# A change to a kernel

A Trainium2 kernel in Tile for eight cores. Each change is traced through the code before it is run; then its result is given, and at the end why.

## The inputs

From the reference program:

~~~python
D_MODEL = 1024
BATCH = 1
SEQ = 256
DEPTH = 2
N_A_LAYERS = DEPTH // 2
N_B_LAYERS = DEPTH - N_A_LAYERS
PLE_DIM = 256
NORM_EPS = 1e-6
GDN_HEADS = 8
GDN_HEAD_DIM = 128
GDN_KEY_DIM = GDN_HEADS * GDN_HEAD_DIM
GDN_VALUE_DIM = GDN_HEADS * GDN_HEAD_DIM
GDN_CONV = 4
GDN_CHUNK = 64
GDN_QKV_DIM = 2 * GDN_KEY_DIM + GDN_VALUE_DIM
GDN_IN_DIM = GDN_QKV_DIM + GDN_VALUE_DIM + 2 * GDN_HEADS
SB_Q_HEADS = 16
SB_KV_HEADS = 4
SB_GROUP = SB_Q_HEADS // SB_KV_HEADS
SB_HEAD_DIM = 64
SB_BLOCK = 128
MOE_GROUPS = 4
MOE_EXPERTS_PER_GROUP = 8
MOE_N_EXPERTS = MOE_GROUPS * MOE_EXPERTS_PER_GROUP
MOE_TOP_K = 2
MOE_D_EXPERT = 256
kernel_name = "yoco_gdn_stickbreak_hmoe"
~~~

The reference program's inputs, by name, type and shape, before any split over the cores:

~~~text
x: bfloat16 [1, 256, 1024]
p: bfloat16 [2, 1, 256, 256]
attn_norm: bfloat16 [2, 1024]
moe_norm: bfloat16 [2, 1024]
ple_norm: bfloat16 [2, 1024]
gdn_w_in: bfloat16 [1, 1024, 4112]
gdn_conv: bfloat16 [1, 4, 3072]
gdn_a_log: bfloat16 [1, 8]
gdn_dt_bias: bfloat16 [1, 8]
gdn_o_norm: bfloat16 [1, 128]
gdn_w_out: bfloat16 [1, 1024, 1024]
kv_norm: bfloat16 [1024]
w_kv: bfloat16 [1024, 512]
sb_w_q: bfloat16 [1, 1024, 1024]
sb_w_out: bfloat16 [1, 1024, 1024]
moe_w_group: bfloat16 [2, 1024, 4]
moe_b_group: bfloat16 [2, 4]
moe_w_expert: bfloat16 [2, 1024, 32]
moe_b_expert: bfloat16 [2, 32]
moe_w_gate: bfloat16 [2, 4, 8, 1024, 256]
moe_w_up: bfloat16 [2, 4, 8, 1024, 256]
moe_w_down: bfloat16 [2, 4, 8, 256, 1024]
ple_w_gate: bfloat16 [2, 1024, 1024]
ple_w_proj: bfloat16 [2, 256, 1024]
final_norm: bfloat16 [1024]
~~~

## The kernel

This version passes the check below. Parts that the changes do not touch are left out, as marked.

~~~python
import math
import concourse.bass as bass
from concourse import mybir
from concourse.masks import make_identity
BF = mybir.dt.bfloat16
HF = mybir.dt.float16
F32 = mybir.dt.float32
I32 = mybir.dt.int32
AF = mybir.ActivationFunctionType
OP = mybir.AluOpType
AX = mybir.AxisListType
ET = mybir.EngineType
ALL = ("core_a", "core_b", "hbm")
GROUPS = [list(range(8))]
EPS = 1e-6
NEG = -30000.0
PAY = 130
SHIFT = 512.0
SLOTS = 32
def input_shard_spec():
    moe = (None, ("core_a", "core_b"), "hbm", None, None)
    col = (None, None, ALL)
    return {
        "moe_w_gate": moe,
        "moe_w_up": moe,
# ... lines 26 to 37 left out
def kernel(tc, ins, outs):
    nc = tc.nc
    V, S, G, T, SY = nc.vector, nc.scalar, nc.gpsimd, nc.tensor, nc.sync
# ... lines 41 to 46 left out
    ):
        o_all = [A.tile([128, 8, 128], HF, name=f"o_all{a}", tag=f"hT{a}", bufs=3) for a in range(2)]
        gd_pool = tc.sbuf_pool(name="gd", bufs=1)
        D = gd_pool.__enter__()
        def bank(dt=F32):
            n = 512 if dt == F32 else 1024
            return PS.tile([128, n], dt, name="bank", tag="bank", bufs=6)
        def acc_bank():
            return PS.tile([128, 512], F32, name="acc", tag="acc", bufs=2)
        x_sb = D.tile([128, 2, 1024], BF, name="x_sb")
# ... lines 57 to 60 left out
        sm1 = D.tile([8, 128], BF, name="sm1")
        S.dma_start(out=sm1[:], in_=ins["attn_norm"][0].rearrange("(k p) -> k p", p=128))
        w_in = D.tile([128, 4, 8, 128], BF, name="w_in")
        w_ab16 = D.tile([128, 8, 16], BF, name="w_ab16")
        S.dma_start(out=w_ab16[:], in_=wiv[:, :, 4096:4112])
        sc2 = D.tile([128, 2], BF, name="sc2")
        S.dma_start(out=sc2[:, 0:1], in_=ins["gdn_a_log"][0:1, :].broadcast_to([128, 1]))
        S.dma_start(out=sc2[:, 1:2], in_=ins["gdn_dt_bias"][0:1, :].broadcast_to([128, 1]))
        S.preload_act_table_set("natural_log_exp_and_others")
        pid = SY.partition_id()
        def load_in(s):
            SY.dma_start(out=w_in[:, s, :, :], in_=wiv[:, :, bass.ds(pid * 128 + s * 1024, 128)])
        load_in(1)
        smc = D.tile([12, 128], BF, name="smc")
# ... lines 75 to 81 left out
        def rows(ap):
            return ap.rearrange("(p k) n -> p k n", k=8)
        w_gu = [W.tile([128, 4, 8, 2, 256], BF, name=f"w_gu{l}") for l in range(2)]
        w_d = [W.tile([128, 4, 2, 1024], BF, name=f"w_d{l}") for l in range(2)]
        gu1_next = [0]
        def load_gu1(n):
            while n:
                m_, k = divmod(gu1_next[0], 8)
                j, i = divmod(m_, 2)
                w = min(n, 8 - k)
                SY.dma_start(
                    out=w_gu[1][:, j, k : k + w, i, :],
                    in_=rows(ins[("moe_w_gate", "moe_w_up")[i]][1, 0, j])[:, k : k + w, :],
                )
                gu1_next[0] += w
                n -= w
        def load_gu(l, js, parts=(0, 1)):
            for j in js:
                for i in parts:
                    SY.dma_start(
                        out=w_gu[l][:, j, :, i, :],
                        in_=rows(ins[("moe_w_gate", "moe_w_up")[i]][l, 0, j]),
                    )
        load_gu(0, (0,))
        sm2 = A.tile([4, 128], BF, name="sm2")
        SY.dma_start(out=sm2[0:2, :], in_=ins["moe_norm"][:, :])
        SY.dma_start(out=sm2[2:4, :], in_=ins["ple_norm"][:, :])
        onc = D.tile([128, 1], BF, name="onc")
        SY.dma_start(out=onc[:], in_=ins["gdn_o_norm"][0:1, :].rearrange("o p -> p o"))
        load_gu(0, (1,))
        gk = A.tile([128, 2, 8], BF, name="gk")
        SY.dma_start(out=gk[:, 0, :], in_=ins["attn_norm"][1].rearrange("(p k) -> p k", k=8))
        SY.dma_start(out=gk[:, 1, :], in_=ins["kv_norm"].rearrange("(p k) -> p k", k=8))
        wrg = [W.tile([128, 8, 4], BF, name=f"wrg{l}") for l in range(2)]
        wre = [W.tile([128, 8, 32], BF, name=f"wre{l}") for l in range(2)]
        wr = [W.tile([128, 8, 36], BF, name=f"wr{l}") for l in range(2)]
        b_r = A.tile([1, 2, 36], BF, name="b_r")
        fn_b = A.tile([128, 128], BF, name="fn_b")
        def load_router(l):
            SY.dma_start(out=wrg[l][:], in_=rows(ins["moe_w_group"][l]))
            SY.dma_start(out=wre[l][:], in_=rows(ins["moe_w_expert"][l]))
        def merge_router(l):
            V.tensor_copy(out=wr[l][:, :, 0:4], in_=wrg[l][:])
            V.tensor_copy(out=wr[l][:, :, 4:36], in_=wre[l][:])
# ... lines 126 to 129 left out
        w_go = W.tile([128, 8, 128], BF, name="w_go")
        SY.dma_start(out=w_go[:], in_=rows(ins["gdn_w_out"][0]))
        p_sb = A.tile([128, 2, 2, 256], BF, name="p_sb")
        w_pg = [W.tile([128, 8, 128], BF, name=f"w_pg{l}") for l in range(2)]
        w_pp = [W.tile([128, 2, 128], BF, name=f"w_pp{l}") for l in range(2)]
        w_q = W.tile([128, 8, 128], BF, name="w_q")
        w_kv = W.tile([128, 8, 2, 64], BF, name="w_kv")
        w_so = W.tile([128, 8, 128], BF, name="w_so")
        gate_t = A.tile([1, 16], F32, name="gate_t")
        ngate = [0]
        def gate(ap):
            i = ngate[0]
            ngate[0] += 1
            SY.dma_start(out=gate_t[0:1, i : i + 1], in_=ap)
        def load_d(l, fs):
            for f in fs:
                for j in range(4):
                    SY.dma_start(
                        out=w_d[l][:, j, f], in_=ins["moe_w_down"][l, 0, j, f * 128 : f * 128 + 128, :]
                    )
        def load_p(l):
            SY.dma_start(out=p_sb[:, l], in_=ins["p"][l, 0].rearrange("(a p) d -> p a d", p=128))
            SY.dma_start(out=w_pp[l][:], in_=ins["ple_w_proj"][l].rearrange("(k p) n -> p k n", p=128))
        def load_ple(l):
            SY.dma_start(out=w_pg[l][:], in_=rows(ins["ple_w_gate"][l]))
        def load_kv(i):
            kvv = rows(ins["w_kv"])
            pid2 = SY.snap((pid // 2) * 64)
            SY.dma_start(out=w_kv[:, :, i, :], in_=kvv[:, :, bass.ds(pid2 + 256 * i, 64)])
        load_gu(0, (3,))
        load_p(0)
        warm = A.tile([128, 512], HF, name="warm")
        V.memset(warm[:], 0.0)
        idf = A.tile([128, 128], F32, name="idf")
        make_identity(nc, idf[:])
        ones_f = A.tile([128, 128], F32, name="ones_f")
        V.memset(ones_f[:], 1.0)
        ones_h = A.tile([128, 128], HF, name="ones_h")
        V.memset(ones_h[:], 1.0)
        zeros_h = A.tile([128, 128], HF, name="zeros_h")
        V.memset(zeros_h[:], 0.0)
        idb = A.tile([128, 128], BF, name="idb")
        V.tensor_copy(out=idb[:], in_=idf[:])
        idh = A.tile([128, 128], HF, name="idh")
        V.tensor_copy(out=idh[:], in_=idf[:])
        mhalf = A.tile([128, 2], F32, name="mhalf")
        V.memset(mhalf[:], -0.5)
        half = A.tile([128, 2], F32, name="half")
        V.memset(half[:], 0.5)
        onest = A.tile([128, 1], F32, name="onest")
        V.memset(onest[:], 1.0)
        m3_up = A.tile([128, 384], HF, name="m3_up")
        m3_incl = D.tile([128, 384], HF, name="m3_incl")
        m3_out = D.tile([128, 384], HF, name="m3_out")
        m2_in = D.tile([128, 256], HF, name="m2_in")
        m_lo = D.tile([128, 128], HF, name="m_lo")
        for t in (m3_up, m3_incl, m3_out):
            V.memset(t[:, 128:256], 0.0)
        ones_b = A.tile([128, 128], BF, name="ones_b")
        V.memset(ones_b[:], 1.0)
        negones_h = A.tile([128, 128], HF, name="negones_h")
        V.memset(negones_h[:], -1.0)
        pid_v = V.partition_id()
        def select(dst, src, cmp, fill, cm, step, base=0):
            G.affine_select(
                out=dst,
                in_=src,
                pattern=[[step, 128]],
                compare_op=cmp,
                fill=fill,
                base=base,
                channel_multiplier=cm,
            )
        u_incl_f = D.tile([128, 128], F32, name="u_incl_f")
        select(u_incl_f[:], ones_f[:], OP.is_ge, 0.0, -1, 1)
        pre = {}
        for n in "qkv":
            pre[n] = D.tile([128, 259], HF, name="pre_" + n)
            G.memset(pre[n][:, 0:3], 0.0)
        bd_a = D.tile([128, 8, 16], HF, name="bd_a")
        bd_b = D.tile([128, 8, 16], HF, name="bd_b")
# ... lines 211 to 231 left out
        m_lo2 = D.tile([128, 128], HF, name="m_lo2")
        V.tensor_scalar(out=m_lo2[:], in0=m_lo[:], scalar1=NEG, scalar2=None, op0=OP.add)
        def evac(i, out_, in_):
            if i % 2 == 0:
                S.copy(out=out_, in_=in_)
            else:
                V.tensor_copy(out=out_, in_=in_)
        def dummy(n, w=512, dst=None):
            p = bank() if dst is None else dst
            for _ in range(n):
                T.matmul(p[:, 0:w], lhsT=warm[:, 0:128], rhs=warm[:, 0:w], start=True, stop=True)
        def row_bcast(dst_psum, col):
            for a in range(2):
                T.matmul(
                    dst_psum[:, a * 128 : a * 128 + 128],
                    lhsT=col[:, a : a + 1].broadcast_to([128, 128]),
                    rhs=idf[:],
                    is_transpose=True,
                    start=True,
                    stop=True,
                )
        dummy(5)
        ss0 = D.tile([128, 2], F32, name="ss0")
        junk = D.tile([128, 2, 1024], BF, name="junk")
# ... lines 256 to 264 left out
        S.activation(out=junk[:, 1], in_=x_sb[:, 1, :], func=AF.Square, accum_out=ss0[:, 1:2])
        psx = [bank(BF) for _ in range(4)]
        where = {0: (0, 0), 1: (0, 1), 2: (1, 0), 3: (1, 1), 4: (2, 0), 5: (2, 1), 6: (3, 0), 7: (3, 1)}
        ps = bank(BF)
        T.transpose(ps[:, 0:8], sm1[:], idb[0:8, 0:8])
        g0 = D.tile([128, 8], F32, name="g0")
# ... lines 271 to 277 left out
        ms0 = D.tile([128, 2], F32, name="ms0")
        rstd0 = D.tile([128, 2], F32, name="rstd0")
        xT = D.tile([128, 8, 256], HF, name="xT")
        def x_out(k):
            b_, i_ = where[k]
            src = psx[b_][:, i_ * 256 : i_ * 256 + 256]
            if b_ != 2:
                V.tensor_scalar(out=xT[:, k, :], in0=src, scalar1=g0[:, k : k + 1], scalar2=None, op0=OP.mult)
            else:
                S.activation(out=xT[:, k, :], in_=src, func=AF.Copy, scale=g0[:, k : k + 1])
        for k in (0, 1, 4, 2):
            x_out(k)
# ... lines 290 to 293 left out
        scf = D.tile([128, 2], F32, name="scf")
# ... lines 295 to 313 left out
        rrow0 = D.tile([128, 256], F32, name="rrow0")
        pj = {}
        def proj(s, ks=range(8)):
            if s not in pj:
                pj[s] = bank()
            for k in ks:
                T.matmul(pj[s][:, 0:256], lhsT=w_in[:, s, k, :], rhs=xT[:, k, :], start=k == 0, stop=k == 7)
        def proj_out(s, n):
            V.tensor_tensor(out=pre[n][:, 3:259], in0=pj[s][:, 0:256], in1=rrow0[:], op=OP.mult)
        ps = bank(BF)
        T.transpose(ps[:, 0:12], smc[:], idb[0:12, 0:12])
        gc = D.tile([128, 12], F32, name="gc")
        proj(1)
        nea = D.tile([128, 1], F32, name="nea")
        S.activation(out=nea[:], in_=scf[:, 0:1], func=AF.Exp)
        S.copy(out=rrow0[:], in_=prr[:, 0:256])
        pabv = pab[:, 0:32].rearrange("p (t i) -> p t i", i=16)
        u = D.tile([128, 2, 2], F32, name="u")
# ... lines 332 to 344 left out
        au = D.tile([128, 2], F32, name="au")
        S.activation(out=au[:], in_=u[:, 0, :], func=AF.Abs)
        S.activation(out=au[:], in_=au[:], func=AF.Exp, scale=-1.0)
        lu = D.tile([128, 2], F32, name="lu")
        S.activation(out=lu[:], in_=au[:], func=AF.Ln, bias=onest[:], scale=1.0)
        S.preload_act_table_set("exp_and_others")
        bi = D.tile([128, 2], F32, name="bi")
        S.activation(out=bi[:], in_=u[:, 1, :], func=AF.Exp)
        dg = D.tile([128, 12, 128], HF, name="dg")
        def diag(e, s, js=range(4)):
            for j in js:
                i = 4 * s + j
                e.tensor_scalar(out=dg[:, i, :], in0=idh[:], scalar1=gc[:, i : i + 1], scalar2=None, op0=OP.mult)
        def conv_fm(s, n):
            p = bank()
            for j in range(4):
                T.matmul(
                    p[:, 0:256], lhsT=dg[:, s * 4 + j, :], rhs=pre[n][:, j : j + 256], start=j == 0, stop=j == 3
                )
            return p
        def silu_th(p, name):
            th = D.tile([128, 256], F32, name=name + "_th")
            S.activation(out=th[:], in_=p[:, 0:256], func=AF.Tanh, scale=0.5)
            return th
        def silu_mul(th, p, name, dt):
            y = D.tile([128, 256], dt, name=name)
            V.scalar_tensor_tensor(out=y[:], in0=th[:], scalar=1.0, in1=p[:, 0:256], op0=OP.add, op1=OP.mult)
            return y
        diag(V, 1)
        diag(G, 2)
        proj_out(1, "k")
        sp = D.tile([128, 2], F32, name="sp")
        V.scalar_tensor_tensor(out=sp[:], in0=u[:, 0, :], scalar=0.0, in1=lu[:], op0=OP.max, op1=OP.add)
        gst = D.tile([128, 2], F32, name="gst")
# ... lines 379 to 387 left out
        cols = D.tile([128, 2, 2], F32, name="cols")
# ... lines 389 to 391 left out
        ksq = D.tile([128, 256], BF, name="ksq")
        V.tensor_copy(out=cols[:, 0, :], in_=pg[:, 0:2])
        V.tensor_scalar(out=cols[:, 1, :], in0=pg[:, 0:2], scalar1=-1.0, scalar2=None, op0=OP.mult)
        S.activation(out=ksq[:], in_=k2[:], func=AF.Square)
        V.tensor_scalar(out=bi[:], in0=bi[:], scalar1=-1.0, scalar2=-1.0, op0=OP.mult, op1=OP.add)
        def rowmat(dst, cs, masks):
            if masks is not None:
                T.matmul(dst, lhsT=idh[:], rhs=masks, start=True, stop=False)
            for i, c in enumerate(cs):
                T.matmul(
                    dst[:, i * 128 : i * 128 + 128],
                    lhsT=c.broadcast_to([128, 128]),
                    rhs=idf[:],
                    is_transpose=True,
                    start=False,
                    stop=i == len(cs) - 1,
                )
# ... lines 409 to 414 left out
        e_in = D.tile([128, 2, 128], F32, name="e_in")
# ... lines 416 to 419 left out
        e_out = D.tile([128, 384], F32, name="e_out")
# ... lines 421 to 425 left out
        s2 = D.tile([128, 2], F32, name="s2")
# ... lines 427 to 429 left out
        kn = D.tile([128, 2], F32, name="kn")
        V.tensor_scalar(out=kn[:], in0=psk[:, 0:2], scalar1=4 * EPS, scalar2=None, op0=OP.add)
        V.reciprocal(out=s2[:], in_=s2[:])
        kq = D.tile([128, 2], F32, name="kq")
        G.tensor_tensor(out=kq[:], in0=kn[:], in1=half[:], op=OP.pow)
        B = D.tile([128, 2, 2, 128], HF, name="B")
        T1 = D.tile([128, 2, 128], HF, name="T1")
# ... lines 437 to 449 left out
        u_strict = A.tile([128, 128], HF, name="u_strict")
        u_rank = A.tile([128, 128], HF, name="u_rank")
        select(u_strict[:], ones_h[:], OP.is_gt, 0.0, -1, 1)
        nl_incl = A.tile([128, 128], HF, name="nl_incl")
        select(nl_incl[:], negones_h[:], OP.is_ge, 0.0, 1, -1)
        iota_s = A.tile([128, 8, SLOTS], F32, name="iota_s")
# ... lines 456 to 462 left out
        B2 = D.tile([128, 2, 2, 128], HF, name="B2")
# ... lines 464 to 469 left out
        S.activation(out=e_out[:, 0:128], in_=pe_o[:, 0:128], func=AF.Exp, bias=cols[:, 0, 0:1])
        S.activation(out=e_out[:, 128:384], in_=pe_o[:, 128:384], func=AF.Exp, bias=cols[:, 0, 1:2])
        rs = D.tile([128, 2], F32, name="rs")
        V.scalar_tensor_tensor(out=rs[:], in0=kq[:], scalar=-0.5, in1=s2[:], op0=OP.mult, op1=OP.mult)
        B4 = D.tile([128, 2, 3, 128], HF, name="B4")
# ... lines 475 to 485 left out
        def conv_v(a):
            for j in range(4):
                T.matmul(
                    pv[:, a * 128 : a * 128 + 128],
                    lhsT=pre["v"][:, a * 128 + j : a * 128 + j + 128],
                    rhs=dg[:, 8 + j, :],
                    start=j == 0,
                    stop=j == 3,
                )
        C = D.tile([128, 2, 128], HF, name="C")
        YR = D.tile([128, 3, 128], HF, name="YR")
        eo = [e_out[:, i * 128 : i * 128 + 128] for i in range(3)]
        pgi = [pgk[:, i * 128 : i * 128 + 128] for i in range(3)]
        def l_out(dst, i):
            b = int(i > 0)
            V.scalar_tensor_tensor(
                out=dst, in0=pgi[i], scalar=s2[:, b : b + 1], in1=eo[i], op0=OP.mult, op1=OP.mult
            )
        l_out(C[:, 0], 0)
        l_out(C[:, 1], 2)
        B8 = D.tile([128, 2, 2, 128], HF, name="B8")
# ... lines 507 to 516 left out
        pvr = D.tile([128, 256], F32, name="pvr")
        for a in range(2):
            S.activation(
                out=pvr[:, a * 128 : a * 128 + 128],
                in_=pv[:, a * 128 : a * 128 + 128],
                func=AF.Copy,
                scale=rs[:, a : a + 1],
            )
        proj(0, range(2, 4))
        pe_a = bank()
        ea = D.tile([128, 384], F32, name="ea")
# ... lines 528 to 536 left out
        TT = D.tile([128, 2, 128], HF, name="TT")
# ... lines 538 to 545 left out
        E1 = D.tile([128, 2, 2, 128], HF, name="E1")
        Y1 = D.tile([128, 384], HF, name="Y1")
        p1 = [bank() for _ in range(2)]
        py = bank()
        for b in range(2):
            T.matmul(p1[b][:, 0:128], lhsT=TT[:, b], rhs=C[:, b], start=True, stop=True)
            T.matmul(p1[b][:, 128:256], lhsT=C[:, b], rhs=TT[:, b], start=True, stop=True)
            evac(b, E1[:, b].rearrange("p i c -> p (i c)"), p1[b][:, 0:256])
        ysl = [slice(0, 128), slice(128, 384)]
        T.matmul(py[:, ysl[0]], lhsT=TT[:, 0], rhs=YR[:, 0], start=True, stop=True)
        T.matmul(
            py[:, ysl[1]], lhsT=TT[:, 1], rhs=YR[:, 1:3].rearrange("p i c -> p (i c)"), start=True, stop=True
        )
        S.copy(out=Y1[:], in_=py[:, 0:384])
        def apply(py, e, y):
            for b in range(2):
                T.matmul(py[:, ysl[b]], lhsT=idh[:], rhs=y[:, ysl[b]], start=True, stop=False)
                T.matmul(py[:, ysl[b]], lhsT=e[b], rhs=y[:, ysl[b]], start=False, stop=True)
        pz_ = acc_bank()
        def z_half(a):
            for k in range(8):
                T.matmul(
                    pz_[:, a * 128 : a * 128 + 128],
                    lhsT=xT[:, k, a * 128 : a * 128 + 128],
                    rhs=w_in[:, 3, k, :],
                    start=k == 0,
                    stop=k == 7,
                )
        E2 = D.tile([128, 2, 2, 128], HF, name="E2")
        Y2 = D.tile([128, 384], HF, name="Y2")
        S.activation(out=ea[:, 0:256], in_=pe_a[:, 0:256], func=AF.Exp, bias=cols[:, 1, 0:1])
        S.activation(out=ea[:, 256:384], in_=pe_a[:, 256:384], func=AF.Exp, bias=cols[:, 1, 1:2])
        p1 = [bank() for _ in range(2)]
        py = bank()
        pq = pj[0][:, 256:512]
        for j in range(4):
# ... lines 582 to 586 left out
        q_th = silu_th(pq, "q2")
        apply(py, [E1[:, b, 1] for b in range(2)], Y1)
        S.copy(out=Y2[:], in_=py[:, 0:384])
        z_half(0)
        r0h = D.tile([128, 2], F32, name="r0h")
        V.tensor_scalar(out=r0h[:], in0=rstd0[:], scalar1=0.5, scalar2=None, op0=OP.mult)
        ms4 = D.tile([128, 2], F32, name="ms4")
        V.tensor_scalar(out=ms4[:], in0=ms0[:], scalar1=4.0, scalar2=None, op0=OP.mult)
        q2 = silu_mul(q_th, pq, "q2", HF)
        E4 = D.tile([128, 2, 128], HF, name="E4")
        Y3 = D.tile([128, 384], HF, name="Y3")
        p1 = bank()
        py = bank()
        for b in range(2):
            T.matmul(p1[:, b * 128 : b * 128 + 128], lhsT=E2[:, b, 0], rhs=E2[:, b, 1], start=True, stop=True)
        z_half(1)
        V.tensor_copy(out=E4[:].rearrange("p b c -> p (b c)"), in_=p1[:, 0:256])
        zth = D.tile([128, 256], F32, name="zth")
        for a in range(2):
            sl = slice(a * 128, a * 128 + 128)
            S.activation(out=zth[:, sl], in_=pz_[:, sl], func=AF.Tanh, scale=r0h[:, a : a + 1])
        apply(py, [E2[:, b, 1] for b in range(2)], Y2)
        S.copy(out=Y3[:], in_=py[:, 0:384])
        pgq = bank()
        T.matmul(pgq[:, 0:256], lhsT=k2[:, 0:128], rhs=q2[:], start=True, stop=True)
        T.matmul(pgq[:, 256:384], lhsT=k2[:, 128:256], rhs=q2[:, 128:256], start=True, stop=True)
        qsq = D.tile([128, 256], BF, name="qsq")
        S.activation(out=qsq[:], in_=q2[:], func=AF.Square, scale=math.sqrt(128 * EPS))
        at = D.tile([128, 384], HF, name="at")
        V.tensor_tensor(out=at[:], in0=pgq[:, 0:384], in1=ea[:], op=OP.mult)
        zg = D.tile([128, 256], F32, name="zg")
        S.preload_act_table_set("natural_log_exp_and_others")
        X = D.tile([128, 384], HF, name="X")
        py = bank()
        apply(py, [E4[:, b] for b in range(2)], Y3)
        V.tensor_copy(out=X[:], in_=py[:, 0:384])
        V.scalar_tensor_tensor(out=zg[:], in0=zth[:], scalar=1.0, in1=pz_[:, 0:256], op0=OP.add, op1=OP.mult)
        pqe = bank()
# ... lines 625 to 628 left out
        qe = D.tile([128, 2], F32, name="qe")
# ... lines 630 to 635 left out
        MT = D.tile([128, 128], HF, name="MT")
# ... lines 637 to 641 left out
        so = D.tile([128, 2], F32, name="so")
        ro = D.tile([128, 2], F32, name="ro")
        on = D.tile([128, 256], HF, name="on")
        o_pay = [A.tile([128, 128], HF, name=f"o_pay{a}") for a in range(2)]
        pot = [bank(HF) for _ in range(2)]
        def out_sq(a):
            S.activation(
                out=junk[:, 0, a * 128 : a * 128 + 128],
                in_=po[a][:, 0:128],
                func=AF.Square,
                scale=math.sqrt(1.0 / 128),
                accum_out=so[:, a : a + 1],
            )
            S.activation(
                out=ro[:, a : a + 1], in_=so[:, a : a + 1], func=AF.Ln, scale=ms4[:, a : a + 1], bias=qe[:, a : a + 1]
            )
            S.activation(out=ro[:, a : a + 1], in_=ro[:, a : a + 1], func=AF.Exp, scale=-0.5)
        onf = D.tile([128, 1], F32, name="onf")
        V.tensor_copy(out=onf[:], in_=onc[:])
# ... lines 661 to 663 left out
        for a in range(2):
# ... lines 665 to 669 left out
            if a == 0:
                S.activation(out=o_pay[a][:], in_=pot[a][:, 0:128], func=AF.Copy, scale=onf[:])
            else:
                V.tensor_scalar(out=o_pay[a][:], in0=pot[a][:, 0:128], scalar1=onf[:], scalar2=None, op0=OP.mult)
        x_c = A.tile([128, 2, 128], BF, name="x_c")
# ... lines 675 to 677 left out
        L = late_pool.__enter__()
        SAME = "R p f -> S p R f"
        ROWS = "R (q i) f -> S (R q) i f"
        links = {}
        link = []
        def whole(d):
            return d if isinstance(d, bass.AP) else d[:]
        def open_link(dsts):
            cm = tc.collective(replica_groups=GROUPS, shared_outs=[whole(d) for d in dsts], sems=len(dsts))
            cc = cm.__enter__()
            link.append((cm, cc))
            for d, sem in zip(dsts, cc.sems):
                links[id(d)] = sem
        def close_link():
            link.pop()[0].__exit__(None, None, None)
        def exchange(moves):
            cc = link[0][1]
            incs = []
            for d, s_, kind, pat in moves:
                sem = links[id(d)]
                incs.append(
                    cc.remote_dma_broadcast_einops(
                        whole(d), s_[:], remote_sem=sem, sizes={"i": 8} if pat == ROWS else None, **{kind: pat}
                    )
                )
            for (d, _, _, _), inc in zip(moves, incs):
                cc.wait_inc(links[id(d)], inc, acquire=[whole(d)])
        def allgather(moves):
            exchange([(d, s_, "repeat", pat) for d, s_, pat in moves])
        def alltoall(dst, src):
            exchange([(dst, src, "rearrange", "R p S f -> S p R f")])
        hTs, sTs = {}, {}
        def share_bufs(*names):
            res = []
            for n in names:
                hTs[n] = [A.tile([128, 8, 128], HF, name=f"{n}hT{a}", tag=f"hT{a}", bufs=3) for a in range(2)]
                sTs[n] = [A.tile([128, 8, 1], F32, name=f"{n}sT{a}", tag=f"sT{a}", bufs=3) for a in range(2)]
                res += hTs[n] + sTs[n]
            return res
        def accs_bank():
            return [acc_bank() for _ in range(2)]
        def share_h(accs, gain, name, kfac, loads, during):
            pay = [A.tile([128, 128], HF, name=f"{name}pay{a}", tag=f"sh_pay{a}", bufs=2) for a in range(2)]
            spay = [A.tile([128, 1], F32, name=f"{name}spay{a}", tag=f"sh_spay{a}", bufs=2) for a in range(2)]
            sq = A.tile([128, 256], BF, name=name + "sq", tag="sh_sq", bufs=2)
# ... lines 723 to 745 left out
            hl = A.tile([128, 2, 256], HF, name=name + "hl", tag="hl", bufs=2)
# ... lines 747 to 752 left out
            for a in range(2):
                ss = A.tile([128, 1], F32, name=f"{name}ss{a}", tag=f"sh_ss{a}", bufs=2)
                V.tensor_reduce(out=ss[:], in_=sT[a][:].rearrange("p r t -> p t r"), axis=AX.X, op=OP.add)
                r.append(A.tile([128, 1], F32, name=f"{name}r{a}", tag=f"sh_r{a}", bufs=2))
                G.tensor_tensor(out=r[a][:], in0=ss[:], in1=mhalf[:, 0:1], op=OP.pow)
            return hT, hl, r
        def residual(accs, hl, which=(0, 1)):
            for a in which:
                for i in range(2):
                    T.matmul(
                        accs[a][:, 0:128],
                        lhsT=idh[:],
                        rhs=hl[:, i, a * 128 : a * 128 + 128],
                        start=i == 0,
                        stop=False,
                    )
        esel = A.tile([32, 32, SLOTS], HF, name="esel")
        gk8 = A.tile([128, 8], BF, name="gk8")
        smT = A.tile([128, 4], F32, name="smT")
        slot = A.tile([128, 1], F32, name="slot")
        b_row = A.tile([128, 2, 36], F32, name="b_row")
        w_q2 = W.tile([128, 8, 128], HF, name="w_q2")
        w_k2 = W.tile([128, 8, 2, 64], HF, name="w_k2")
        w_v2 = W.tile([128, 8, 64], HF, name="w_v2")
        def prep():
# ... lines 778 to 790 left out
            V.tensor_scalar(out=gk8[:], in0=gk[:, 0], scalar1=0.125, scalar2=None, op0=OP.mult)
            slot_i = L.tile([128, 1], I32, name="slot_i")
            G.iota(slot_i[:], [[0, 1]], base=0, channel_multiplier=1)
            V.tensor_scalar(out=slot_i[:], in0=slot_i[:], scalar1=SLOTS - 1, scalar2=None, op0=OP.bitwise_and)
            V.tensor_copy(out=slot[:], in_=slot_i[:])
            V.tensor_scalar(out=slot[:], in0=slot[:], scalar1=-SHIFT, scalar2=None, op0=OP.add)
            dummy(6)
        def fold_q():
            G.tensor_tensor(
                out=w_q2[:], in0=w_q[:], in1=gk8[:].unsqueeze(2).broadcast_to([128, 8, 128]), op=OP.mult
            )
        def fold_k():
            for i in range(2):
                G.tensor_tensor(
                    out=w_k2[:, :, i, :],
                    in0=w_kv[:, :, 0, :],
                    in1=gk[:, 1, :].unsqueeze(2).broadcast_to([128, 8, 64]),
                    op=OP.mult,
                )
        def fold_v():
            V.tensor_tensor(
                out=w_v2[:],
                in0=w_kv[:, :, 1, :],
                in1=gk[:, 1, :].unsqueeze(2).broadcast_to([128, 8, 64]),
                op=OP.mult,
            )
        def embed(l):
            ps = bank(BF)
            for kk in range(2):
                for a in range(2):
                    T.transpose(
                        ps[:, kk * 256 + a * 128 : kk * 256 + a * 128 + 128],
                        p_sb[:, l, a, kk * 128 : kk * 128 + 128],
                        idb[:],
                    )
            pT = L.tile([128, 2, 256], HF, name=f"pT{l}", tag="pT")
            S.copy(out=pT[:].rearrange("p k t -> p (k t)"), in_=ps[:, 0:512])
            return pT
        def embed_out(l, pT):
            pe = bank()
            for a in range(2):
                for kk in range(2):
                    T.matmul(
                        pe[:, a * 128 : a * 128 + 128],
                        lhsT=pT[:, kk, a * 128 : a * 128 + 128],
                        rhs=w_pp[l][:, kk, :],
                        start=kk == 0,
                        stop=kk == 1,
                    )
            e = L.tile([128, 256], HF, name=f"emb{l}", tag="emb")
            S.activation(out=e[:], in_=pe[:, 0:256], func=AF.Copy, scale=0.5)
            return e
        def moe(acc, l):
            nm_ = f"m{l}"
            def tl(shape, dt, n, bufs=1):
                return L.tile(shape, dt, name=nm_ + n, tag="mp_" + n, bufs=bufs)
            def during(hl):
                S.preload_act_table_set("exp_and_others")
                dummy(4)
            def loads():
                if l == 0:
                    load_d(0, (0,))
                    load_d(0, (1,))
                    load_ple(0)
                    load_kv(1)
                    load_gu1(11)
                else:
                    load_gu1(64 - gu1_next[0])
                    load_d(1, (0, 1))
            hT, hl, rstd = share_h(acc, smT[:, l : l + 1], nm_, 1.0, loads, during)
            pr = [bank() for _ in range(2)]
            h_tok = tl([128, 2, 8, 128], HF, "tok")
            lg = tl([128, 2, 36], F32, "lg")
            gm = tl([128, 2], F32, "gm")
            d = tl([128, 2, 4], F32, "d")
            em = tl([128, 2, 4, 8], F32, "em")
            mx = tl([128, 2, 8], F32, "mx")
            for a in range(2):
                for k in range(8):
                    T.matmul(pr[a][:, 0:36], lhsT=hT[a][:, k, 0:128], rhs=wr[l][:, k, :], start=k == 0, stop=k == 7)
                ps = bank(HF)
                for k in range(8):
                    T.transpose(ps[:, k * 128 : k * 128 + 128], hT[a][:, k, 0:128], idh[:])
                S.activation(
                    out=h_tok[:, a].rearrange("p k d -> p (k d)"), in_=ps[:, 0:1024], func=AF.Copy, scale=rstd[a][:]
                )
            def logits(a):
                V.scalar_tensor_tensor(
                    out=lg[:, a, :],
                    in0=pr[a][:, 0:36],
                    scalar=rstd[a][:],
                    in1=b_row[:, l, :],
                    op0=OP.mult,
                    op1=OP.add,
                )
            def group_max(a):
                V.tensor_reduce(out=gm[:, a : a + 1], in_=lg[:, a, 0:4], axis=AX.X, op=OP.max)
            def group_gap(a):
                V.tensor_scalar(
                    out=d[:, a, :], in0=lg[:, a, 0:4], scalar1=gm[:, a : a + 1], scalar2=None, op0=OP.subtract
                )
            def in_group(a):
                V.scalar_tensor_tensor(
                    out=em[:, a],
                    in0=d[:, a].unsqueeze(2).broadcast_to([128, 4, 8]),
                    scalar=1e30,
                    in1=lg[:, a, 4:36].rearrange("p (g e) -> p g e", e=8),
                    op0=OP.mult,
                    op1=OP.add,
                )
            def top(a):
                V.max(out=mx[:, a, :], in_=em[:, a].rearrange("p g e -> p (g e)"))
# ... lines 903 to 932 left out
            P = tl([128, 8, SLOTS], HF, "P")
# ... lines 934 to 942 left out
            OH = [tl([128, 2, 256], HF, f"OH{i}") for i in range(4)]
            def spread(b_, i):
                for r in (2 * i, 2 * i + 1):
                    T.matmul(
                        b_[:, (r % 2) * 256 : (r % 2) * 256 + 256],
                        lhsT=esel[:, 4 * r : 4 * r + 4, :].rearrange("p e s -> p (e s)"),
                        rhs=rank[:],
                        start=True,
                        stop=True,
                    )
            def one_hot(i):
                src = ph[i][:, 0:512] if staged[i] is None else staged[i][:]
                V.tensor_scalar(
                    out=OH[i][:].rearrange("p r t -> p (r t)"), in0=src, scalar1=slot[:], scalar2=None, op0=OP.is_equal
                )
            staged = [None] * 4
            def stage(i):
                staged[i] = tl([128, 512], HF, f"st{i}")
                S.copy(out=staged[i][:], in_=ph[i][:, 0:512])
# ... lines 962 to 1023 left out
            for f in range(2):
                S.activation(out=th[:, f], in_=pgu[f][:, 0:128], func=AF.Tanh, scale=0.5)
                V.scalar_tensor_tensor(
                    out=th[:, f], in0=th[:, f], scalar=1.0, in1=pgu[f][:, 0:128], op0=OP.add, op1=OP.mult
                )
                if f == 1:
                    for j in range(4):
                        for a in range(2):
                            T.matmul(
                                pws[32 * j : 32 * j + 32, 0:1],
                                lhsT=P[:, a * 4 + j, :],
                                rhs=wh[:, a, j : j + 1],
                                start=a == 0,
                                stop=a == 1,
                                tile_position=(0, 32 * j),
                            )
                    pT = embed(l)
                    T.transpose(pst[0][:, 0:128], hh[:, 0], idh[:])
                    V.tensor_copy(out=hhT[:, 0], in_=pst[0][:, 0:128])
                V.tensor_tensor(out=hh[:, f], in0=pgu[f][:, 128:256], in1=th[:, f], op=OP.mult)
            ph = accs_bank()
            for i in range(2):
                spread(ph[i], i)
            T.transpose(pst[1][:, 0:128], hh[:, 1], idh[:])
            S.copy(out=ws[:], in_=pws[:, 0:1])
            stage(0)
            stage(1)
            V.tensor_copy(out=hhT[:, 1], in_=pst[1][:, 0:128])
            yg = [tl([128, 8, 64], HF, f"yg{i}") for i in range(2)]
            py = [bank() for _ in range(4)]
            for f in range(2):
                for q in range(4):
                    h, g = divmod(q, 2)
                    for j in range(4):
                        T.matmul(
                            py[q][32 * j : 32 * j + 32, 0:256].rearrange("p (s c) -> p s c", c=64),
                            lhsT=hhT[:, f, 32 * j : 32 * j + 32],
                            rhs=w_d[l][:, j, f].rearrange("p (s c) -> p s c", c=128)[
                                :, 4 * g : 4 * g + 4, 64 * h : 64 * h + 64
                            ],
                            start=f == 0,
                            stop=f == 1,
                            tile_position=(0, 32 * j),
                        )
            ph += [bank() for _ in range(2)]
            for i in range(2, 4):
                spread(ph[i], i)
            cv = nc.values_load(cnti[0:1, 0:1], min_val=0, max_val=256)
            close_link()
            with tc.If(cv > SLOTS):
                iota_r = tl([128, 8, SLOTS], F32, "iota_r")
                V.tensor_copy(out=iota_r[:], in_=iota_s[:])
                slot_r = tl([128, 1], F32, "slot_r")
                V.tensor_copy(out=slot_r[:], in_=slot[:])
                nri = tl([1, 1], I32, "nri")
                V.tensor_scalar(out=nri[:], in0=cnti[:], scalar1=SLOTS - 1, scalar2=None, op0=OP.add)
                V.tensor_scalar(out=nri[:], in0=nri[:], scalar1=5, scalar2=None, op0=OP.arith_shift_right)
                pos = tl([128, 64], F32, "pos")
                pf = acc_bank()
                T.matmul(pf[:, 0:64], lhsT=u_rank[:], rhs=sel[:].rearrange("p a j -> p (a j)"), start=True, stop=False)
                T.matmul(pf[:, 32:64], lhsT=ones_h[:], rhs=sel[:, 0, :], start=False, stop=True)
                V.tensor_copy(out=pos[:], in_=pf[:, 0:64])
                Pr = tl([128, 8, SLOTS], HF, "Pr")
                xr = tl([128, 8, 128], HF, "xr")
                tr = tl([128, 2, 128], F32, "tr")
                hr = tl([128, 2, 128], HF, "hr")
                hrT = tl([128, 2, 128], HF, "hrT")
                wsr = tl([128, 1], F32, "wsr")
                yr = tl([128, 8, 128], HF, "yr")
                YR_ = tl([128, 8, 128], HF, "YR_")
                OHr = tl([128, 8, 256], HF, "OHr")
                nr = nc.values_load(nri[0:1, 0:1], min_val=1, max_val=8)
                with tc.For_i(1, nr, 1):
                    V.tensor_scalar(out=iota_r[:], in0=iota_r[:], scalar1=float(SLOTS), scalar2=None, op0=OP.add)
                    V.tensor_scalar(out=slot_r[:], in0=slot_r[:], scalar1=float(SLOTS), scalar2=None, op0=OP.add)
                    V.tensor_tensor(
                        out=Pr[:].rearrange("p (a j) s -> p a j s", a=2),
                        in0=pos[:]
                        .rearrange("p (a j) -> p a j", a=2)[:, :, mine]
                        .unsqueeze(3)
                        .broadcast_to([128, 2, 4, SLOTS]),
                        in1=iota_r[:].rearrange("p (a j) s -> p a j s", a=2),
                        op=OP.is_equal,
                    )
                    for q in range(4):
                        pf = acc_bank()
# ... lines 1110 to 1120 left out
                    for f in range(2):
                        pf = acc_bank()
                        for k in range(8):
                            for j in range(4):
# ... lines 1125 to 1131 left out
                                )
                        S.activation(out=tr[:, f], in_=pf[:, 0:128], func=AF.Tanh, scale=0.5)
                        V.scalar_tensor_tensor(
                            out=tr[:, f], in0=tr[:, f], scalar=1.0, in1=pf[:, 0:128], op0=OP.add, op1=OP.mult
# ... lines 1136 to 1177 left out
                        spread(pf, i)
                        V.tensor_scalar(
                            out=OHr[:, 2 * i : 2 * i + 2, :].rearrange("p r t -> p (r t)"),
                            in0=pf[:, 0:512],
                            scalar1=slot_r[:],
                            scalar2=None,
                            op0=OP.is_equal,
                        )
                    pa = accs_bank()
                    residual(pa, hl)
                    for a in range(2):
                        for r in range(8):
                            T.matmul(
                                pa[a][:, 0:128],
                                lhsT=YR_[:, r, :],
                                rhs=OHr[:, r, a * 128 : a * 128 + 128],
                                start=False,
                                stop=r == 7,
                            )
                    for a in range(2):
                        sl = slice(a * 128, a * 128 + 128)
                        V.tensor_copy(out=hl[:, 0, sl], in_=pa[a][:, 0:128])
                        V.tensor_tensor(out=hl[:, 1, sl], in0=pa[a][:, 0:128], in1=hl[:, 0, sl], op=OP.subtract)
            acc2 = accs_bank()
            residual(acc2, hl)
            YA = tl([128, 8, 128], HF, "YA")
            YAh = [YA[:, :, 0:64], YA[:, :, 64:128]]
            open_link(YAh + (share_bufs("p0", "at") + o2_all + share_bufs("m1") if l == 0 else share_bufs("p1") + f_all + f_sT))
            for q in range(4):
                h, g = divmod(q, 2)
                dst = yg[h][:, 4 * g : 4 * g + 4, :].rearrange("p s c -> p (s c)")
                if q % 2 == 0:
                    S.activation(out=dst, in_=py[q][:, 0:256], func=AF.Copy, scale=ws[:])
                else:
                    V.tensor_scalar(out=dst, in0=py[q][:, 0:256], scalar1=ws[:], scalar2=None, op0=OP.mult)
                    alltoall(YAh[h], yg[h])
            stage(2)
            stage(3)
            e = embed_out(l, pT)
            gate(yg[0][0:1, 7, 62:64].bitcast(F32))
            if l == 0:
                load_p(1)
                load_gu1(6)
            else:
                load_ple(1)
                SY.dma_start(out=fn_b[:], in_=ins["final_norm"].rearrange("(o n) -> o n", o=1).broadcast_to([128, 128]))
            for i in range(4):
                one_hot(i)
            dummy(1)
            for a in range(2):
                for r in range(8):
                    T.matmul(
                        acc2[a][:, 0:128],
                        lhsT=YA[:, r, :],
                        rhs=OH[r // 2][:, r % 2, a * 128 : a * 128 + 128],
                        start=False,
                        stop=r == 7,
                    )
            return acc2, e
        o2_all = [L.tile([128, 8, 128], HF, name=f"o2_all{a}") for a in range(2)]
        f_all = [L.tile([128, 8, 128], HF, name=f"f_all{a}") for a in range(2)]
        f_sT = [L.tile([128, 8, 1], F32, name=f"f_sT{a}") for a in range(2)]
        open_link(o_all + share_bufs("m0"))
        allgather([(o_all[a], o_pay[a], ROWS) for a in range(2)])
        gate(o_pay[0][0:1, 0:2].bitcast(F32))
        SY.dma_start(out=w_q[:], in_=rows(ins["sb_w_q"][0]))
        load_kv(0)
        load_router(1)
        prep()
        acc = accs_bank()
        for a in range(2):
            T.matmul(acc[a][:, 0:128], lhsT=x_c[:, a, :], rhs=idb[:], start=True, stop=False)
        for a in range(2):
            for k in range(8):
                T.matmul(acc[a][:, 0:128], lhsT=w_go[:, k, :], rhs=o_all[a][:, k, :], start=False, stop=k == 7)
            dummy(1, 128)
        acc, e = moe(acc, 0)
        def ple_gate(acc, l, e, middle):
            nm_ = f"p{l}"
            def loads():
                if l == 0:
                    SY.dma_start(out=w_so[:], in_=rows(ins["sb_w_out"][0]))
                    load_gu1(9)
            hT, hl, rh = share_h(acc, smT[:, 2 + l : 3 + l], nm_, 4.0, loads, lambda hl: dummy(2))
            th = L.tile([128, 256], HF, name=nm_ + "th", tag="pth")
            m = L.tile([128, 256], HF, name=nm_ + "m", tag="pm")
            pg_ = [bank() for _ in range(2)]
            def z_th(a):
                for k in range(8):
                    T.matmul(
                        pg_[a][:, 0:128], lhsT=hT[a][:, k, 0:128], rhs=w_pg[l][:, k, :], start=k == 0, stop=k == 7
                    )
                sl = slice(a * 128, a * 128 + 128)
                S.activation(out=th[:, sl], in_=pg_[a][:, 0:128], func=AF.Tanh, scale=rh[a][:])
            def half(a):
                sl = slice(a * 128, a * 128 + 128)
                V.tensor_tensor(out=m[:, sl], in0=th[:, sl], in1=e[:, sl], op=OP.mult)
            z_th(0)
            middle(hl)
            z_th(1)
            return m, hl, half
        nxt = []
        def ple0_middle(hl):
            nxt.append(accs_bank())
            residual(nxt[0], hl)
            for a in range(2):
                T.matmul(nxt[0][a][:, 0:128], lhsT=e[:, a * 128 : a * 128 + 128], rhs=idh[:], start=False, stop=False)
            fold_v()
# ... lines 1286 to 1292 left out
        def at_during(hl):
            S.preload_act_table_set("natural_log_exp_and_others")
            merge_router(1)
            for i in range(2):
                T.matmul(pz[i][:, 0:384], lhsT=idh[:], rhs=m3_up[:], start=True, stop=False)
            dummy(2)
        def at_loads():
            load_gu1(35)
# ... lines 1301 to 1305 left out
        rr = L.tile([128, 256], F32, name="rr")
        kq_ = L.tile([128, 2, 256], HF, name="kqT")
        kT, qT = kq_[:, 0], kq_[:, 1]
        vt = L.tile([128, 2, 64], HF, name="vt")
        def row(a):
            T.matmul(
                prr[a][:, 0:128], lhsT=rstd[a][:].broadcast_to([128, 128]), rhs=idf[:], is_transpose=True, start=True, stop=True
            )
        def drain(a):
            sl = slice(a * 128, a * 128 + 128)
            S.copy(out=rr[:, sl], in_=prr[a][:, 0:128])
            V.tensor_tensor(
                out=kq_[:, :, sl],
                in0=pkq[a][:, 0:256].rearrange("p (i c) -> p i c", i=2),
                in1=rr[:, sl].unsqueeze(1).broadcast_to([128, 2, 128]),
                op=OP.mult,
            )
# ... lines 1323 to 1343 left out
        for a in range(2):
            S.activation(out=vt[:, a, :], in_=pv_[:, a * 64 : a * 64 + 64], func=AF.Copy, scale=rstd[a][:])
        pr_ = [[bank() for _ in range(2)] for _ in range(2)]
        hp = [slice(64 * i, 64 * i + 64) for i in range(2)]
# ... lines 1348 to 1364 left out
        zc = [L.tile([128, 256], F32, name=f"zc{i}") for i in range(3)]
        spz = [L.tile([128, 256], HF, name=f"spz{i}") for i in range(3)]
        atn = [L.tile([128, 256], HF, name=f"atn{i}") for i in range(3)]
        o2_pay = [L.tile([128, 128], HF, name=f"o2_pay{a}") for a in range(2)]
# ... lines 1369 to 1372 left out
        def clip(u_):
            for i, src, dst in parts[u_]:
                V.tensor_scalar(out=zc[u_][:, dst], in0=pz[i][:, src], scalar1=60.0, scalar2=None, op0=OP.min)
        def expz(u_):
            S.activation(out=zc[u_][:], in_=zc[u_][:], func=AF.Exp)
        def log1p(u_):
            S.activation(out=zc[u_][:], in_=zc[u_][:], func=AF.Ln, bias=1.0, scale=1.0)
        def logits_of(u_):
            for i, src, dst in parts[u_]:
                V.tensor_tensor(out=spz[u_][:, dst], in0=pz[i][:, src], in1=zc[u_][:, dst], op=OP.max)
                p = pr_[int(u_ > 0)][i]
                n = 256 if u_ else 128
                T.matmul(p[:, 0:n], lhsT=nl_incl[:], rhs=spz[u_][:, dst], start=False, stop=u_ == 0)
                if u_:
                    T.matmul(p[:, 0:128], lhsT=negones_h[:], rhs=spz[u_][:, 128:256], start=False, stop=True)
        def weights(u_):
            for i, src, dst in parts[u_]:
                n = 256 if u_ else 128
                S.activation(out=atn[u_][:, dst], in_=pr_[int(u_ > 0)][i][:, 0:n], func=AF.Exp)
# ... lines 1392 to 1436 left out
        uu = L.tile([128, 256], F32, name="uu")
        pt = []
        def ple1_middle(hl):
            pt.append(bank())
            for a in range(2):
                sl = slice(a * 128, a * 128 + 128)
                for i in range(2):
                    T.matmul(pt[0][:, sl], lhsT=hl[:, i, sl], rhs=idh[:], start=i == 0, stop=i == 1)
            V.tensor_tensor(out=uu[:], in0=pt[0][:, 0:256], in1=e[:], op=OP.add)
        m, hl, half = ple_gate(acc, 1, e, ple1_middle)
        h6 = L.tile([128, 256], F32, name="h6")
        f_pay = [L.tile([128, 128], HF, name=f"f_pay{a}") for a in range(2)]
        f_sp = [L.tile([128, 1], F32, name=f"f_sp{a}") for a in range(2)]
        sqf = L.tile([128, 256], BF, name="sqf")
        ssp = L.tile([128, 2], F32, name="ssp")
        sls = [slice(0, 128), slice(128, 256)]
        def f_out(a):
            V.tensor_tensor(out=f_pay[a][:], in0=h6[:, sls[a]], in1=fn_b[:], op=OP.mult)
        def f_sum(a):
            V.tensor_scalar(
                out=f_sp[a][:],
                in0=ssp[:, a : a + 1],
                scalar1=1.0 / 1024,
                scalar2=EPS / 8,
                op0=OP.mult,
                op1=OP.add,
            )
        def f_sq(a):
            S.activation(out=sqf[:, sls[a]], in_=h6[:, sls[a]], func=AF.Square, accum_out=ssp[:, a : a + 1])
        def f_add(a):
            V.tensor_tensor(out=h6[:, sls[a]], in0=m[:, sls[a]], in1=uu[:, sls[a]], op=OP.add)
# ... lines 1468 to 1482 left out
        rf = L.tile([128, 2], F32, name="rf")
        fo = [L.tile([128, 8, 128], BF, name=f"fo{a}") for a in range(2)]
        def f_scale(a):
            r_ = rf[:, a : a + 1]
            V.tensor_reduce(out=r_, in_=f_sT[a][:].rearrange("p r t -> p t r"), axis=AX.X, op=OP.add)
            if a == 0:
                G.tensor_tensor(out=r_, in0=r_, in1=mhalf[:, 0:1], op=OP.pow)
            else:
                S.activation(out=r_, in_=r_, func=AF.Ln)
                S.activation(out=r_, in_=r_, func=AF.Exp, scale=-0.5)
        def f_write(a, lo, hi, on_act):
            src = f_all[a][:, lo:hi, :]
            dst = fo[a][:, lo:hi, :]
            r_ = rf[:, a : a + 1]
            if on_act:
                S.activation(out=dst, in_=src, func=AF.Copy, scale=r_)
            else:
                V.tensor_scalar(out=dst, in0=src, scalar1=r_, scalar2=None, op0=OP.mult)
            (S if on_act else SY).dma_start(
                out=out[0, a * 128 : a * 128 + 128, lo * 128 : hi * 128], in_=dst.rearrange("p r d -> p (r d)")
            )
# ... lines 1504 to 1511 left out
~~~

## The check

Each version is built for the chip and then run in the instruction-level simulator with its race detector on. The run must end, and the outputs must be finite and agree with the reference within bounds. A version can fail by a data race, a semaphore race, a deadlock, NaN or inf, wrong values, a read of memory that it has not written, or a refusal by the build. The simulator fills memory that was never written with NaN and refuses most reads of bytes that still belong to an earlier tile. Tile gives a tile its slot at its first write; tiles of one tag take their slots in the order in which the code first writes them, while other ready work may be reordered; a deadlock over slots is found when the kernel is built.

## Change 1, to the kernel above

~~~diff
--- before.py
+++ after.py
@@ -826,7 +826,7 @@
             pT = L.tile([128, 2, 256], HF, name=f"pT{l}", tag="pT")
             S.copy(out=pT[:].rearrange("p k t -> p (k t)"), in_=ps[:, 0:512])
             return pT
-        def embed_out(l, pT):
+        def embed_out(pT, l):
             pe = bank()
             for a in range(2):
                 for kk in range(2):
@@ -837,9 +837,7 @@
                         start=kk == 0,
                         stop=kk == 1,
                     )
-            e = L.tile([128, 256], HF, name=f"emb{l}", tag="emb")
-            S.activation(out=e[:], in_=pe[:, 0:256], func=AF.Copy, scale=0.5)
-            return e
+            return pe
         def moe(acc, l):
             nm_ = f"m{l}"
             def tl(shape, dt, n, bufs=1):
@@ -1068,6 +1066,7 @@
             ph += [bank() for _ in range(2)]
             for i in range(2, 4):
                 spread(ph[i], i)
+            pe = embed_out(pT, l)
             cv = nc.values_load(cnti[0:1, 0:1], min_val=0, max_val=256)
             close_link()
             with tc.If(cv > SLOTS):
@@ -1213,7 +1212,8 @@
                     alltoall(YAh[h], yg[h])
             stage(2)
             stage(3)
-            e = embed_out(l, pT)
+            e = L.tile([128, 256], HF, name=f"emb{l}", tag="emb")
+            S.activation(out=e[:], in_=pe[:, 0:256], func=AF.Copy, scale=0.5)
             gate(yg[0][0:1, 7, 62:64].bitcast(F32))
             if l == 0:
                 load_p(1)
~~~

### Trace

**Step 1. Hunks in order.**
- `embed_out` signature: arguments swapped to `(pT, l)`.
- `embed_out` tail: the `e` tile and its scaled copy go. The function returns `pe`, an F32 PSUM tile of tag "bank" (bufs=6).
- After `spread(ph[i], i)` for i = 2, 3: `pe = embed_out(pT, l)` is added ahead of `values_load`, `close_link()` and `tc.If`.
- After `stage(3)`: the `e` tile (tag "emb", [128, 256] HF) and the copy from `pe[:, 0:256]` are written inline.

**Step 2. Do the swapped arguments still meet their uses?** The call is `embed_out(pT, l)`, the signature `(pT, l)`. Inside, `lhsT=pT[:, kk, ...]` and `w_pp[l][:, kk, :]` keep their names. `pT` is the [128, 2, 256] HF tile from `pT = embed(l)` in the `if f == 1` branch, which runs before the new call. The `pT` bound inside `embed` is local. Names and shapes hold.

**Step 3. Are the operands written before the moved read?** `pT` is filled by `S.copy(out=pT[:]...)` from `ps[:, 0:512]`. `w_pp[0]` is loaded by `load_p(0)` near the start. `w_pp[1]` is loaded by `load_p(1)` at the tail of the l = 0 pass, so it precedes the l = 1 read. Tile orders each read after its writer.

**Step 4. Accumulation inside the new bank.** For a = 0: kk = 0 has start, kk = 1 has stop, columns 0:128. For a = 1: the same on 128:256. The second group's start clears the bits of the whole bank, but by then the first group is closed and its data stays, as the Trainium skill's PSUM page states. Values are unchanged. The ScalarE copy reads exactly 0:256, all written, and an HF SBUF output is legal.

**Step 5. Bank slots at the added call.** Which "bank" tiles are live there? Taking first writes in order:
- `py = [bank() for _ in range(4)]`: the f/q/j loop writes py[0], py[1], py[2], py[3] at f = 0. That is four slots.
- `ph = accs_bank()` holds ph[0] and ph[1] under tag "acc", so they take no "bank" slot.
- `ph += [bank() for _ in range(2)]`: `spread(ph[2], 2)` and `spread(ph[3], 3)` take slots five and six.
- `pe` is the seventh, and bufs is 6.

Older tiles of the tag have already had to give up their slots for these six. So `pe` can start only when one of py[0..3], ph[2] or ph[3] is released.

**Step 6. Where are those six last read?**
- py[0] and py[2]: `S.activation(out=dst, in_=py[q][:, 0:256], ... scale=ws[:])`.
- py[1] and py[3]: `V.tensor_scalar(out=dst, in0=py[q][:, 0:256], ...)`.
- ph[2] and ph[3]: `stage(2)` and `stage(3)`.

All six readers stand after `with tc.If(cv > SLOTS)`. Before the change, `embed_out` followed all of them, so the earliest py bank was free when `pe` was first written. Now the first write of `pe` stands before the If and every possible release stands behind it.

**Step 7. Can the readers move ahead of `pe`?** The reader of py[0] is on ScalarE, not on TensorE, and needs only py[0], `ws` and `yg`, none of which comes from `pe`. In one straight block the cycle would dissolve. Between them, however, stands a runtime If scheduled as a discrete unit, with a dynamic loop inside. If the code before the If must be emitted before the branch, `pe` waits for a release by instructions that lie past that branch. If the If unit and later reads may pass a blocked matmul, the build succeeds. The printed lines do not settle which. The natural reading of a control-flow boundary makes a slot cycle.

**Step 8. Does the If body release anything?** The printed lines in the body use `acc_bank()` and `accs_bank()` for PSUM, and none reads `py`, `ph[2]` or `ph[3]`. Lines left out there are not guessed at. All six are still needed after the If, so the body cannot hold their last reads.

**Step 9. Remaining places.** `e` has the same tag, shape and consumer as before. The copy still follows `stage(3)` on ScalarE. Should `pe` obtain a slot, the later `dummy(1)` bank comes after it in tag order and adds no cycle.

**Step 10. Weighing.** Races, stale data and wrong values are closed by steps 2 to 4. What remains is one finding: seven "bank" tiles demanded before the If against six slots, with all releases behind it. The forecast is a slot deadlock found at build. A pass remains possible if the builder lets the If and the `py` reads overtake `pe`.

Verdict before the run: it deadlocks (chance of passing: 30 in 100).

### Result

The version deadlocked.

~~~text
concourse.bass_interp.DeadlockException: Deadlock detected!
Tile bank_1073 (needed by I-1074, InstMatmult from kernel.py::833) is waiting for a slot of tag 'bank' (without tag= or offset=, a tile's tag is its name) of pool 'ps' (bufs=6); all of that tag's slots are held by bank_1031, bank_1032, bank_1033, bank_1034, bank_1067, bank_1068.
If the tiles on a line above must be live at the same time, raise bufs= for their tag or give some of them another tag.
Core 0, ins I-1075, InstMatmult from kernel.py::833 deadlocked waiting for instruction I-1074, InstMatmult from kernel.py::833 to start in instruction I-1075
Core 0, ins I-1076, InstMatmult from kernel.py::833 deadlocked waiting for instruction I-1075, InstMatmult from kernel.py::833 to start in instruction I-1076
Core 0, ins I-1081, InstTensorLoad from kernel.py::1070 deadlocked waiting for instruction I-1077, InstMatmult from kernel.py::833 to start in instruction I-1081
Core 0, ins I-1092, BassTileConditionalBlock from kernel.py::1072 deadlocked waiting for instruction I-1081, InstTensorLoad from kernel.py::1070 to start in instruction I-1092
Core 0, ins I-1341, InstMatmult from kernel.py::762 deadlocked waiting for instruction I-1335, InstTensorCopy from kernel.py::1198 to complete in instruction I-1341
Core 0, ins I-1341, InstMatmult from kernel.py::762 deadlocked waiting for instruction I-1317, InstMatmult from kernel.py::762 to start in instruction I-1341
Core 0, ins I-1341, InstMatmult from kernel.py::762 deadlocked waiting for instruction I-1102, InstMatmult from kernel.py::1082 to start in instruction I-1341
Core 0, ins I-1341, InstMatmult from kernel.py::762 deadlocked waiting for instruction I-1092, Bas
~~~

## Trying a fix

Step 5 found this fault: `bank_1073` is `pe`, the seventh tile against bufs=6; `bank_1031` to `bank_1034` are the four `py` tiles and `bank_1067`, `bank_1068` are `ph[2]`, `ph[3]`. One repair is to supply columns without a slot; `py[2][:, 256:512]` is unused.

~~~diff
--- before.py
+++ after.py
@@ -827,6 +827,5 @@
             S.copy(out=pT[:].rearrange("p k t -> p (k t)"), in_=ps[:, 0:512])
             return pT
-        def embed_out(pT, l):
-            pe = bank()
+        def embed_out(pT, l, pe):
             for a in range(2):
                 for kk in range(2):
@@ -1067,5 +1066,5 @@
             for i in range(2, 4):
                 spread(ph[i], i)
-            pe = embed_out(pT, l)
+            pe = embed_out(pT, l, py[2][:, 256:512])
             cv = nc.values_load(cnti[0:1, 0:1], min_val=0, max_val=256)
             close_link()
~~~

No seventh slot is asked for before the If, so the cycle is gone. The new `start` clears bits in the bank of `py[2]`, but its groups are closed and their data in columns 0:256 stay. `py[2]` is now held until the copy after `stage(3)`; the other five slots can serve `dummy(1)`. The remaining risk is small: an effect on scheduling in lines left out, or a second fault that the deadlock hid. Chance of passing: 90 in 100.

The patched version passed the check.

The pass confirms that the projection can stay ahead of the If once it asks for no slot of its own; the patched version was not run on a chip. The patch cures the fault and keeps the whole change: matmuls before the If, copy after `stage(3)`. It gives up a little freedom: the scaling of `py[2]` now also waits for the projection's matmuls in its bank, and that bank stays held until the copy.

## Why change 1 failed

A tile can start only when its tag has a free slot, and a slot comes free only after the last use of the tile in it. Here every such use stands behind the If, and the If stands behind the new tile's matmuls, so neither can go first. The rule is Tile's slot allocation, applied while the instructions are ordered. Before the change, `embed_out(l, pT)` stood after all six readers, which freed the slots.

On a chip. The build stops while the instructions are being ordered, so no program exists and nothing reaches a chip.

The trace in hindsight. The forecast was right, and steps 5 and 6 decided it. Step 7 left open whether the If and later reads might overtake the blocked matmul; the result settles it, since the `values_load` read waits for the projection's matmuls, the conditional block waits for that read, and no later read had released any of the six slots. That in one straight block the cycle would dissolve was not run. Step 8 did not need the left-out lines of the If body: all six tiles are read after the If, so no last read can stand inside it. The pass of the patched version showed no second fault.

To carry over. When a PSUM tile's first write moves ahead of a `tc.If`, count the tiles of its tag already written there whose last uses stand after the If. If they fill bufs, the If waits for the moved write, and none of those last uses can go ahead of the If, as here, the moved tile can get no slot.
